# A change to a kernel

A Trainium2 kernel in Tile for eight cores. Each change is traced through the code before it is run; then its result is given, and at the end why.

## The inputs

From the reference program:

~~~python
D_MODEL = 2048
BATCH = 1
SEQ = 256
DEPTH = 1
CHUNK = 64
MIX_WIDTH = D_MODEL
RET_HEADS = 4
RET_DIM = MIX_WIDTH // 2 // RET_HEADS
RET_WIDTH = RET_HEADS * RET_DIM
ATT_Q_HEADS = 16
ATT_KV_HEADS = 2
ATT_GROUP = ATT_Q_HEADS // ATT_KV_HEADS
ATT_DIM = (MIX_WIDTH - RET_WIDTH) // ATT_Q_HEADS
ATT_WIDTH = ATT_Q_HEADS * ATT_DIM
ATT_KV_WIDTH = ATT_KV_HEADS * ATT_DIM
WINDOW = 128
WINDOW_CHUNKS = WINDOW // CHUNK
D_FF = 5632
CONV_WIDTH = 3
RET_ROT_BASE = 10000.0
EPS = 1e-6
IN_WIDTH = 4 * RET_WIDTH + ATT_WIDTH + 2 * ATT_KV_WIDTH
N_MOD = 6
kernel_name = "hybrid_retention_swa_convglu_adaln"
_drawn_inputs = setup_float32
def setup_float32(seed: int = 0) -> dict:
    key = jax.random.key(0)
    ks = jax.random.split(key, 20)
    f32 = jnp.float32
    n = lambda k, shape, s: jax.random.normal(k, shape, f32) * s
    return {
        "x": n(ks[0], (BATCH, SEQ, D_MODEL), 1.0),
        "c": n(ks[1], (BATCH, D_MODEL), 1.0),
        "w_ada": n(ks[2], (DEPTH, D_MODEL, N_MOD * D_MODEL), 0.5 * D_MODEL ** -0.5),
        "b_ada": n(ks[3], (DEPTH, N_MOD * D_MODEL), 0.02),
        "g_mix": 1.0 + n(ks[4], (DEPTH, D_MODEL), 0.05),
        "w_in": n(ks[5], (DEPTH, D_MODEL, IN_WIDTH), D_MODEL ** -0.5),
        "b_in": n(ks[6], (DEPTH, IN_WIDTH), 0.02),
        "sinks": n(ks[7], (DEPTH, ATT_Q_HEADS), 1.0),
        "w_out": n(ks[8], (DEPTH, MIX_WIDTH, D_MODEL), MIX_WIDTH ** -0.5),
        "g_ffn": 1.0 + n(ks[9], (DEPTH, D_MODEL), 0.05),
        "w_up": n(ks[10], (DEPTH, D_MODEL, 2 * D_FF), D_MODEL ** -0.5),
        "w_conv": n(ks[11], (DEPTH, CONV_WIDTH, D_FF), CONV_WIDTH ** -0.5),
        "b_conv": n(ks[12], (DEPTH, D_FF), 0.02),
        "w_down": n(ks[13], (DEPTH, D_FF, D_MODEL), D_FF ** -0.5),
        "w_final_ada": n(ks[14], (D_MODEL, 2 * D_MODEL), 0.5 * D_MODEL ** -0.5),
        "b_final_ada": n(ks[15], (2 * D_MODEL,), 0.02),
        "g_final": 1.0 + n(ks[16], (D_MODEL,), 0.05),
    }
def setup_float32(seed=0):
    import zlib
    import numpy as np
    out = dict(_drawn_inputs(seed))
    spreads = {}
    factors = {'g_mix': 4.289, 'b_in': 6.597, 'sinks': 8.0, 'g_ffn': 3.695, 'b_conv': 8.0}
    for name, (base, spread) in spreads.items():
        noise = np.random.default_rng([zlib.crc32(name.encode()), seed]).standard_normal(out[name].shape)
        drawn = base * np.exp(spread * noise) if base else spread * noise
        out[name] = __import__('jax').numpy.asarray(drawn.astype(out[name].dtype))
    for name, factor in factors.items():
        out[name] = (out[name] * factor).astype(out[name].dtype)
    return out
def setup_inputs():
    return {k: jnp.asarray(v).astype(jnp.bfloat16) for k, v in setup_float32(0).items()}
~~~

## The kernel

This version passes the check below.

~~~python
import contextlib
import numpy as np
import ml_dtypes
import concourse.bass as bass
import concourse.tile as tile
from concourse import mybir
from concourse.kernels.custom_comms.operand import get_peer_info
from concourse.libnrt import ArmIdentity
from concourse.replica_groups import get_cc_xor_peer_info
F32 = mybir.dt.float32
BF = mybir.dt.bfloat16
AF = mybir.ActivationFunctionType
ALU = mybir.AluOpType
AX = mybir.AxisListType
EIGHT = ("core_a", "core_b", "hbm")
EPS = 1e-6
def input_shard_spec():
    return {
        "g_mix": (None, EIGHT),
        "g_ffn": (None, EIGHT),
        "g_final": (EIGHT,),
        "w_out": (None, None, EIGHT),
        "w_conv": (None, None, EIGHT),
        "b_conv": (None, EIGHT),
        "w_down": (None, EIGHT, None),
    }
def _tables():
    bf = ml_dtypes.bfloat16
    t = {}
    pos = np.arange(256, dtype=np.float64)
    freq = 10000.0 ** (-np.linspace(0.0, 1.0, 128))
    ang = freq[:, None] * pos[None, :]
    t["rot"] = np.stack([np.cos(ang), np.sin(ang)], axis=1).astype(bf)
    D = np.zeros((8, 128, 3, 128), np.float32)
    a = np.arange(128)
    for pid in range(8):
        h = pid // 2
        lg = np.log(1.0 - 2.0 ** (-5.0 - h))
        for b, (s0, t0) in enumerate([(0, 0), (0, 128), (128, 128)]):
            s = (s0 + a)[:, None]
            tt = (t0 + a)[None, :]
            ok = (s // 64) <= (tt // 64)
            D[pid, :, b, :] = np.where(ok, np.exp(lg * np.abs(tt - s)) / 16.0, 0.0)
    t["D"] = D.astype(bf)
    sel = np.zeros((8, 128, 128), np.float32)
    for pid in range(8):
        h = pid // 4
        for o in range(128):
            sel[pid, 64 * h + o % 64, o] = 1.0
    t["sel"] = sel.astype(bf)
    t["idb"] = np.eye(128, dtype=np.float32).astype(bf)
    t["idf"] = np.eye(128, dtype=np.float32)
    return t
def kernel(tc, ins, outs):
    nc = tc.nc
    G = [list(range(8))]
    out = outs[0]
    T = _tables()
    dt_rot = nc.inline_tensor(T["rot"], name="t_rot")
    dt_D = nc.inline_tensor(T["D"], name="t_D")
    dt_sel = nc.inline_tensor(T["sel"], name="t_sel")
    dt_idb = nc.inline_tensor(T["idb"], name="t_idb")
    dt_idf = nc.inline_tensor(T["idf"], name="t_idf")
    pid = nc.partition_id()
    p2 = pid % 2
    j = pid // 2
    stack = contextlib.ExitStack()
    stack.enter_context(tc.manual_schedule())
    sb = stack.enter_context(tc.sbuf_pool(name="sb", bufs=1))
    wk = stack.enter_context(tc.sbuf_pool(name="wk", bufs=2))
    adw = stack.enter_context(tc.sbuf_pool(name="adw", bufs=24))
    ps = stack.enter_context(tc.psum_pool(name="ps", bufs=1))
    def bank(shape, name, dt, tag, bufs):
        t = ps.tile([128, 512 * (4 // mybir.dt.size(dt))], dt, name=name, tag=tag, bufs=bufs)
        n = int(np.prod(shape[1:]))
        v = t[0 : shape[0], 0:n]
        return v if len(shape) == 2 else v.rearrange("p (a b) -> p a b", a=shape[1])
    def acc(shape, name, dt=F32):
        return bank(shape, name, dt, "acc", 5)
    def ms(shape, name, dt=F32):
        return bank(shape, name, dt, "ms", 2)
    W = 132
    KT = [128] * 5 + [64]
    own = 256 * pid
    off = [256 * j + 1024 * p2, 4096 + 256 * j - 2048 * p2, 5120 - p2 * (2048 - 256 * j)]
    def agbuf(name):
        return sb.tile([128, 8 * 2 * W], BF, name=name, tag="ag", bufs=8)
    inflight = []
    def wdma(out, in_, depth=4, after=None):
        d = nc.sync.dma_start(out=out, in_=in_)
        if after is not None:
            tc.add_manual_dep(
                d.ins,
                after.ins.name,
                mybir.DependencyInfo(mybir.DependencyClass.Sync, mybir.DependencyReason.DATA),
                reason="an exchange goes first",
            )
        if len(inflight) >= depth:
            tc.add_manual_dep(
                d.ins,
                inflight[-depth].ins.name,
                mybir.DependencyInfo(mybir.DependencyClass.Sync, mybir.DependencyReason.DATA),
                reason="few loads in flight",
            )
        inflight.append(d)
    wdn5 = sb.tile([128, 2048], BF, name="wdn5")
    cT = sb.tile([128, 16], BF, name="cT")
    nc.sync.dma_start(out=cT[:], in_=ins["c"][0, :].rearrange("(p k) -> p k", p=128))
    xr = [agbuf(f"xr{h}") for h in range(2)]
    def x_load(h):
        wdma(out=xr[h][:, 0:2048], in_=ins["x"][0, 128 * h : 128 * h + 128, :])
    idb = sb.tile([128, 128], BF, name="idb")
    nc.scalar.dma_start(out=idb[:], in_=dt_idb[:, :])
    idf = sb.tile([128, 128], F32, name="idf")
    nc.scalar.dma_start(out=idf[:], in_=dt_idf[:, :])
    negh = sb.tile([128, 1], F32, name="negh")
    onesf = sb.tile([128, 128], F32, name="onesf")
    vrow = sb.tile([65, 2560], BF, name="vrow")
    nc.vector.memset(vrow[32:33, 2112:2176], 0.0)
    voff = {}
    cur = {0: 0, 32: 0, 64: 0}
    def vload(name, src, n, a=None, pr=0, eng=None):
        o = cur[pr]
        voff[name] = (pr, o)
        dst = vrow[pr : pr + 1, o : o + n]
        if a is not None:
            dst = dst.rearrange("o (a b) -> o a b", a=a)
        (eng or nc.gpsimd).dma_start(out=dst, in_=src)
        cur[pr] += n
    vload(
        "b_ada", ins["b_ada"][0:1, :].rearrange("o (a b) -> o a b", a=6)[:, :, bass.ds(own, 256)], 1536, 6
    )
    vload("g_mix", ins["g_mix"][0:1, :], 256)
    nc.gpsimd.memset(negh[:], -0.5)
    nc.gpsimd.memset(onesf[:], 1.0)
    gsall = sb.tile([128, 8, 2], F32, name="gsall")
    shall = sb.tile([128, 8, 2], F32, name="shall")
    bufs1 = [agbuf(f"ag{i}") for i in range(6)]
    ss2all = [sb.tile([128, 8, 1], F32, name=f"ss2all{h}") for h in range(2)]
    qx = [sb.tile([128, 2, 128], BF, name=f"qx{h}") for h in range(2)]
    cst1 = contextlib.ExitStack()
    x2p = sb.tile([128, 8, 64], F32, name="x2p")
    x2t = sb.tile([128, 8, 64], F32, name="x2t")
    cc = cst1.enter_context(
        tc.collective(replica_groups=G, shared_outs=[gsall[:], shall[:], *[t[:] for t in (*qx, *ss2all, *bufs1)]], sems=10)
    )
    sems = list(cc.sems)
    for s in range(3):
        vload(f"b_in{s}", ins["b_in"][0:1, bass.ds(off[s], 256)], 256)
    wada = ins["w_ada"][0].rearrange("(p k) n -> p k n", p=128)
    wfin = ins["w_final_ada"].rearrange("(p k) n -> p k n", p=128)
    adaw = {}
    def ada_load(m, between=()):
        adaw[m] = []
        for q in range(4):
            if q < len(between):
                between[q]()
            t = adw.tile([128, 4, 256], BF, name=f"ada{m}_{q}", tag="w2k")
            src, c0 = (wada, m * 2048) if m < 6 else (wfin, (m - 6) * 2048)
            wdma(out=t[:], in_=src[:, 4 * q : 4 * q + 4, bass.ds(c0 + own, 256)])
            adaw[m].append(t)
    rot = sb.tile([128, 2, 256], BF, name="rot")
    Dt = sb.tile([128, 3, 128], BF, name="Dt")
    sel = sb.tile([128, 128], BF, name="sel")
    win = {}
    winv = ins["w_in"][0].rearrange("(k p) n -> p k n", p=128)
    def win_load(s, qs):
        for q in qs:
            t = adw.tile([128, 4, 256], BF, name=f"win{s}_{q}", tag="w2k")
            wdma(out=t[:], in_=winv[:, 4 * q : 4 * q + 4, bass.ds(off[s], 256)], depth=4)
            win[s, q] = t
    sinkr = sb.tile([1, 4], BF, name="sinkr")
    x_load(0)
    x_load(1)
    ada_load(1)
    win_load(0, range(2))
    ada_load(0)
    win_load(0, range(2, 4))
    wdma(out=rot[:], in_=dt_rot[:, :, :])
    win_load(2, range(4))
    wdma(out=sel[:], in_=dt_sel[bass.ds(pid, 1)].rearrange("o p t -> p (o t)"))
    win_load(1, range(4))
    wdma(out=Dt[:], in_=dt_D[bass.ds(pid, 1)].rearrange("o p b t -> p (o b) t"))
    ada_load(2)
    ada_load(4)
    wout = []
    for q in range(4):
        t = adw.tile([128, 4, 256], BF, name=f"wout{q}", tag="w2k")
        wdma(out=t[:], in_=ins["w_out"][0].rearrange("(k p) n -> p k n", p=128)[:, 4 * q : 4 * q + 4, :])
        wout.append(t)
    ada_load(3)
    GW = [384, 320]
    G0 = [0, 384]
    wup = {}
    wupv = ins["w_up"][0].rearrange("(k p) n -> p k n", p=128)
    for g in range(2):
        for q in range(8):
            wup[g, q] = sb.tile([128, 2, 2, GW[g]], BF, name=f"wup{g}_{q}")
    def wup_load(pieces, after=None):
        for g, q, ab in pieces:
            wdma(
                out=wup[g, q][:, :, ab, :],
                in_=wupv[:, 2 * q : 2 * q + 2, bass.ds(5632 * ab + G0[g] + 704 * pid, GW[g])],
                depth=4 if g == 0 else 5,
                after=after,
            )
            after = None
    wpieces = [(g, q, ab) for g in range(2) for q in range(8) for ab in range(2)]
    def gather(dst, src, rep="R p c -> S p R c"):
        r = sems.pop(0)
        inc = cc.remote_dma_broadcast_einops(dst, src, remote_sem=r, repeat=rep)
        cc.wait_inc(r, inc, acquire=[dst])
    def msggather(msg, buf):
        gather(buf[:].bitcast(F32).rearrange("p (r c) -> p r c", r=8), msg[:].rearrange("p c f -> p (c f)").bitcast(F32))
        return buf[:].rearrange("p (r c f) -> p r c f", r=8, c=2)
    def pairsend(h):
        r = sems.pop(0)
        for arm in tc.SwitchCoreId([mybir.EngineType.Pool], n=128):
            peer = get_cc_xor_peer_info(arm.logical, 1)
            cc.remote_dma(
                qx[h][:],
                rq[h][:],
                remote_sem=r,
                pid=peer.peer_pid,
                routing_id=peer.peer_routing_id,
                dma_engine_mask=peer.peer_dma_mask,
            )
        cc.wait_inc(r, peer.peer_dma_mask.bit_count(), acquire=[qx[h][:]])
    TK = [(0, 128), (128, 64), (192, 64)]
    def alltoall(dst, src):
        r = sems.pop(0)
        inc = cc.remote_dma_broadcast_einops(dst, src, remote_sem=r, rearrange="R p S f -> S p R f")
        cc.wait_inc(r, inc, acquire=[dst])
    def halfgather(src, buf):
        dst = buf[:, 0:2048].rearrange("p (r c f) -> p r c f", r=8, c=2)
        gather(dst, src, "R p c f -> S p R c f")
        return dst
    oneb = sb.tile([128, 1], BF, name="oneb")
    nc.vector.memset(oneb[:], 1.0)
    warmt = sb.tile([128, 256], BF, name="warmt")
    nc.vector.memset(warmt[:], 0.0)
    vcol = sb.tile([128, 64], F32, name="vcol")
    nc.vector.memset(vcol[:], 0.0)
    maskl = sb.tile([128, 64], BF, name="maskl")
    maskr = sb.tile([128, 64], BF, name="maskr")
    nc.vector.memset(maskl[:], 0.0)
    nc.vector.memset(maskr[:], 0.0)
    for r in (0, 64):
        nc.vector.memset(maskl[r : r + 1, :], 1.0)
        nc.vector.memset(maskr[r : r + 1, :], -1e30)
    onesb = sb.tile([128, 128], BF, name="onesb")
    nc.vector.memset(onesb[:], 1.0)
    onesrow = sb.tile([1, 128], BF, name="onesrow")
    nc.vector.memset(onesrow[:], 1.0)
    s2t = sb.tile([128, 2, 320], BF, name="s2t")
    glu = sb.tile([128, 6, 256], BF, name="glu")
    warmps = ps.tile([128, 512], F32, name="warmps", tag="warm", bufs=1)
    def warm(n):
        for _ in range(n):
            nc.tensor.matmul(warmps[:, 0:256], warmt[:, 0:128], warmt[:], start=True, stop=True)
    cth = sb.tile([128, 16], F32, name="cth")
    nc.scalar.activation(cth[:], cT[:], AF.Tanh, scale=0.5)
    cact2 = sb.tile([128, 16], F32, name="cact2")
    nc.vector.scalar_tensor_tensor(out=cact2[:], in0=cth[:], scalar=1.0, in1=cT[:], op0=ALU.add, op1=ALU.mult)
    cact = sb.tile([128, 16], BF, name="cact")
    nc.vector.tensor_scalar(out=cact[:], in0=cact2[:], scalar1=0.5, scalar2=None, op0=ALU.mult)
    hT = sb.tile([128, 16, 258], BF, name="hT", tag="hx")
    ss1 = sb.tile([128, 4], F32, name="ss1")
    xo = sb.tile([128, 2, 256], BF, name="xo")
    lo, hi = slice(0, 1024), slice(1024, 2048)
    rr1 = [sb.tile([128, 1], F32, name=f"rr_1{h}") for h in range(2)]
    def x_stats(h):
        x = xr[h][:, 0:2048]
        nc.scalar.activation(wdn5[:, lo], x[:, lo], AF.Square, accum_out=ss1[:, 2 * h : 2 * h + 1])
        nc.vector.tensor_tensor_reduce(
            out=wdn5[:, hi], in0=x[:, hi], in1=x[:, hi], scale=1.0, scalar=0.0, op0=ALU.mult, op1=ALU.add,
            accum_out=ss1[:, 2 * h + 1 : 2 * h + 2],
        )
        nc.scalar.copy(out=xo[:, h, :], in_=xr[h][:, bass.ds(own, 256)])
        v = sb.tile([128, 1], F32, name=f"rv_1{h}")
        nc.vector.tensor_tensor(out=v[:], in0=ss1[:, 2 * h : 2 * h + 1], in1=ss1[:, 2 * h + 1 : 2 * h + 2], op=ALU.add)
        nc.vector.tensor_scalar(out=v[:], in0=v[:], scalar1=1.0 / 2048, scalar2=EPS, op0=ALU.mult, op1=ALU.add)
        nc.gpsimd.tensor_tensor(out=rr1[h][:], in0=v[:], in1=negh[:], op=ALU.pow)
    def x_norm(h):
        x = xr[h][:, 0:2048]
        for s in (lo, hi):
            nc.vector.tensor_scalar(out=x[:, s], in0=x[:, s], scalar1=rr1[h][:], scalar2=None, op0=ALU.mult)
    def x_transpose(h, g):
        px = acc([128, 8, 128], f"px{h}{g}", BF)
        for k in range(8):
            kt = 8 * g + k
            nc.tensor.transpose(px[:, k, :], xr[h][:, 128 * kt : 128 * kt + 128], idb[:])
        cp = nc.scalar.copy if g else nc.vector.tensor_copy
        cp(out=hT[:, 8 * g : 8 * g + 8, 128 * h : 128 * h + 128], in_=px)
    def hscale():
        for k in range(16):
            v = hT[:, k, 0:256]
            gs = gsall[:, k // 2, k % 2 : k % 2 + 1]
            if k % 3 == 2:
                nc.scalar.activation(v, v, AF.Copy, scale=gs)
            else:
                nc.vector.tensor_scalar(out=v, in0=v, scalar1=gs, scalar2=None, op0=ALU.mult)
    warm(10)
    x_stats(0)
    vload("w_conv", ins["w_conv"][0:1].rearrange("o k f -> o (k f)"), 2112, pr=32)
    vload("b_conv", ins["b_conv"][0:1, :], 704, pr=64)
    x_stats(1)
    vload("g_ffn", ins["g_ffn"][0:1, :], 256, pr=64)
    vload("g_fin", ins["g_final"][:].rearrange("(o f) -> o f", o=1), 256, pr=64)
    vload(
        "b_fin",
        ins["b_final_ada"][:].rearrange("(o a b) -> o a b", o=1, a=2)[:, :, bass.ds(own, 256)],
        512,
        2,
        64,
    )
    nc.gpsimd.dma_start(out=sinkr[:], in_=ins["sinks"][0:1, bass.ds(4 * j, 4)])
    x_norm(0)
    x_norm(1)
    base = {0: 0, 32: 20, 64: 38}
    ccur = dict(base)
    pcol = {}
    def col(src, n=128):
        pr, src_ap = src
        c = ccur[pr]
        lc = c - base[pr]
        nc.tensor.matmul(pcol[pr][0:n, lc : lc + 1], src_ap, oneb[pr : pr + 1, 0:1], start=True, stop=True)
        ccur[pr] += 1
        return c
    def vsl(name, o, n=128):
        pr, v = voff[name]
        return pr, vrow[pr : pr + 1, v + o : v + o + n]
    def colcopy(pr, c0, c1):
        nc.vector.tensor_copy(out=vcol[:, c0:c1], in_=pcol[pr][:, c0 - base[pr] : c1 - base[pr]])
    C = {}
    def columns0():
        pcol[0] = ms([128, 20], "pcol0")
        for m in range(6):
            for ct in range(2):
                C["b_ada", m, ct] = col(vsl("b_ada", 256 * m + 128 * ct))
        for ct in range(2):
            C["g_mix", ct] = col(vsl("g_mix", 128 * ct))
        colcopy(0, 0, 14)
    def columns_in():
        pcol[0] = ms([128, 20], "pcoli")
        e = vsl("b_in0", 0, 256)[1].rearrange("o (c two) -> o two c", two=2)
        for eo in range(2):
            C["b_in", 0, eo] = col((0, e[:, eo, :]))
        for s in (1, 2):
            for ct in range(2):
                C["b_in", s, ct] = col(vsl(f"b_in{s}", 128 * ct))
        colcopy(0, 14, 20)
    sinkc = sb.tile([128, 4], F32, name="sinkc")
    nsink = sb.tile([128, 4], F32, name="nsink")
    wsum = sb.tile([128, 6], F32, name="wsum")
    cw = [20, 26, 32]
    def columns1():
        pcol[32] = ms([128, 20], "pcol32")
        for k in range(3):
            for f in range(6):
                C["w_conv", k, f] = col(vsl("w_conv", 704 * k + 128 * f))
        colcopy(32, 20, 38)
        nc.gpsimd.tensor_tensor(out=wsum[:], in0=vcol[:, 20:26], in1=vcol[:, 26:32], op=ALU.add)
        nc.gpsimd.tensor_tensor(out=wsum[:], in0=wsum[:], in1=vcol[:, 32:38], op=ALU.add)
    def columns2():
        pcol[64] = ms([128, 20], "pcol64")
        for f in range(6):
            C["b_conv", f] = col(vsl("b_conv", 128 * f))
        for m in range(2):
            for ct in range(2):
                C["b_ada", 6 + m, ct] = col(vsl("b_fin", 256 * m + 128 * ct))
        for nm in ("g_ffn", "g_fin"):
            for ct in range(2):
                C[nm, ct] = col(vsl(nm, 128 * ct))
        colcopy(64, 38, 52)
        psk = ms([128, 4], "psk")
        nc.tensor.matmul(psk[:], onesrow[:], sinkr[:], start=True, stop=True)
        nc.vector.tensor_copy(out=sinkc[:], in_=psk[:])
        nc.vector.tensor_scalar(out=nsink[:], in0=psk[:], scalar1=-1.0, scalar2=None, op0=ALU.mult)
    mod = sb.tile([128, 16], F32, name="mod")
    def ada(m):
        ada_mod(m, ada_mm(m))
    def ada_mm(m, pm=None, ks=range(16)):
        if pm is None:
            pm = ms([128, 2], f"pm{m}")
        for k in ks:
            for ct in range(2):
                nc.tensor.matmul(
                    pm[:, ct : ct + 1],
                    adaw[m][k // 4][:, k % 4, 128 * ct : 128 * ct + 128],
                    cact[:, k : k + 1],
                    start=k == 0 and ct == 0,
                    stop=k == 15 and ct == 1,
                )
        return pm
    def ada_mod(m, pm):
        c0 = C["b_ada", m, 0]
        nc.vector.tensor_tensor(out=mod[:, 2 * m : 2 * m + 2], in0=pm, in1=vcol[:, c0 : c0 + 2], op=ALU.add)
    def gscale(m, gname):
        t = sb.tile([128, 2], F32, name=f"gs{m}")
        c0 = C[gname, 0]
        nc.vector.scalar_tensor_tensor(
            out=t[:], in0=mod[:, 2 * m : 2 * m + 2], scalar=1.0, in1=vcol[:, c0 : c0 + 2], op0=ALU.add, op1=ALU.mult
        )
        return t
    def rstd_a(ssum, name, scale):
        n = ssum.shape[1]
        v = sb.tile([128, n], F32, name=f"rv_{name}")
        nc.vector.tensor_scalar(out=v[:], in0=ssum, scalar1=scale, scalar2=EPS, op0=ALU.mult, op1=ALU.add)
        r = sb.tile([128, n], F32, name=f"rr_{name}")
        for i in range(n):
            nc.gpsimd.tensor_tensor(out=r[:, i : i + 1], in0=v[:, i : i + 1], in1=negh[:], op=ALU.pow)
        return r
    def rstd_b(r, name, lhs, dst):
        d = wk.tile([128, 2, 128], BF, name=f"rd_{name}", tag="rd")
        nc.vector.tensor_scalar(out=d[:, 0, :], in0=idb[:], scalar1=r, scalar2=None, op0=ALU.mult)
        nc.vector.scalar_tensor_tensor(out=d[:, 1, :], in0=idb[:], scalar=r, in1=d[:, 0, :], op0=ALU.mult, op1=ALU.subtract)
        pb = ms([128, 128], f"pb_{name}")
        for i in range(2):
            nc.tensor.matmul(pb[:], lhs[:], d[:, i, :], start=i == 0, stop=i == 1)
        nc.scalar.copy(out=dst, in_=pb[:])
    columns0()
    warm(16)
    pm1 = ada_mm(1, None, range(8))
    x_transpose(0, 0)
    ada_mm(1, pm1, range(8, 12))
    x_transpose(0, 1)
    ada_mm(1, pm1, range(12, 16))
    ada_mod(1, pm1)
    gs1 = gscale(1, "g_mix")
    gather(gsall[:], gs1[:])
    x_transpose(1, 0)
    x_transpose(1, 1)
    columns_in()
    columns1()
    nc.gpsimd.memset(s2t[:, :, 0:64], 0.0)
    nc.gpsimd.memset(glu[64:128, 5, :], 0.0)
    hscale()
    bias1 = sb.tile([128, 6], F32, name="bias1")
    def proj_banks(s):
        return [acc([128, 257], f"pj{s}{o}") for o in range(2)]
    def wcol(s, k, o):
        w = win[s, k // 4][:, k % 4, :]
        if s == 0:
            return w.rearrange("p (c two) -> p two c", two=2)[:, o, :]
        return w[:, 128 * o : 128 * o + 128]
    def proj(s, ks, pp, n=257):
        for k in ks:
            for o in range(2):
                nc.tensor.matmul(pp[o][:, 0:n], wcol(s, k, o), hT[:, k, 0:n], start=k == 0, stop=k == 15)
    def proj_sh(s):
        psh = ms([128, 2], f"psh{s}")
        for k in range(16):
            for o in range(2):
                nc.tensor.matmul(
                    psh[:, o : o + 1], wcol(s, k, o), hT[:, k, 256:257], start=k == 0 and o == 0, stop=k == 15 and o == 1
                )
        proj_bias(s, psh)
    def proj_bias(s, src):
        c0 = C["b_in", s, 0]
        nc.vector.tensor_tensor(out=bias1[:, 2 * s : 2 * s + 2], in0=src, in1=vcol[:, c0 : c0 + 2], op=ALU.add)
    def proj_ev(s, pp):
        c0 = C["b_in", s, 0]
        b = bias1[:, 2 * s : 2 * s + 2]
        dst = s1t[:, :, 0:256] if s == 1 else s2t[:, :, 64:320]
        for o in range(2):
            nc.vector.tensor_tensor(out=b[:, o : o + 1], in0=pp[o][:, 256:257], in1=vcol[:, c0 + o : c0 + o + 1], op=ALU.add)
        nc.vector.tensor_scalar(out=dst[:, 0, :], in0=pp[0][:, 0:256], scalar1=b[:, 0:1], scalar2=None, op0=ALU.add)
        nc.scalar.activation(dst[:, 1, :], pp[1][:, 0:256], AF.Identity, bias=b[:, 1:2])
    def rb_b(rb, n):
        return rb[:].unsqueeze(1).to_broadcast([128, n, 128])
    rq = [sb.tile([128, 2, 128], BF, name=f"rq{h}") for h in range(2)]
    def seg0(h, p):
        tok = slice(128 * h, 128 * h + 128)
        ua = wk.tile([128, 2, 128], F32, name=f"ua{h}", tag="ua")
        ub = wk.tile([128, 2, 128], F32, name=f"ub{h}", tag="ub")
        for u, z in ((ua, 0), (ub, 1)):
            for o in range(2):
                nc.vector.scalar_tensor_tensor(
                    out=u[:, o, :], in0=p[o][:, tok], scalar=bias1[:, o : o + 1], in1=rot[:, o ^ z, tok], op0=ALU.add, op1=ALU.mult
                )
        nc.vector.tensor_tensor(out=rq[h][:, 0, :], in0=ua[:, 0, :], in1=ua[:, 1, :], op=ALU.subtract)
        nc.vector.tensor_tensor(out=rq[h][:, 1, :], in0=ub[:, 0, :], in1=ub[:, 1, :], op=ALU.add)
    s1t = sb.tile([128, 2, 256], BF, name="s1t")
    warm(4)
    p0 = proj_banks(0)
    proj(0, range(8), p0, 256)
    ada(0)
    gather(shall[:], mod[:, 0:2])
    proj(0, range(8, 16), p0, 256)
    xT = sb.tile([128, 2, 256], BF, name="xT")
    nc.gpsimd.memset(wdn5[64:128, :], 0.0)
    nc.vector.tensor_copy(out=hT[:, :, 256], in_=shall[:].rearrange("p r c -> p (r c)"))
    proj_sh(0)
    columns2()
    pp2 = proj_banks(2)
    proj(2, range(16), pp2)
    seg0(0, p0)
    pairsend(0)
    seg0(1, p0)
    pairsend(1)
    p1 = proj_banks(1)
    proj(1, range(6), p1)
    proj_ev(2, pp2)
    vn = sb.tile([128, 2, 256], BF, name="vn")
    kd = sb.tile([128, 320], BF, name="kd")
    vw = sb.tile([128, 4, 64], BF, name="vw")
    both = [sb.tile([128, 2, 2, 128], BF, name=f"both{h}") for h in range(2)]
    mixm = [sb.tile([128, 2, 128], BF, name=f"mixm{h}") for h in range(2)]
    S, st, po, pro, pss = {}, {}, {}, {}, {}
    wk2 = {}
    def wt(shape, dt, name, h):
        t = wk.tile(shape, dt, name=f"{name}{h}", tag=name)
        wk2[name, h] = t
        return t
    gg = [sb.tile([128, 2, 128], F32, name=f"gg{h}") for h in range(2)]
    def att_common():
        pk = ms([128, 320], "pk")
        nc.tensor.matmul(pk[:], sel[:], s2t[:, 0, :], start=True, stop=True)
        nc.scalar.copy(out=kd[:], in_=pk[:])
        pv = ms([128, 4, 64], "pvw")
        for c_ in range(4):
            nc.tensor.matmul(pv[:, c_, :], s2t[:, 1, 64 * c_ : 64 * c_ + 128], sel[:, 0:64], start=True, stop=True)
        nc.vector.tensor_copy(out=vw[:], in_=pv[:])
    def ret_gate(h):
        g = s2t[:, :, 64 + 128 * h : 192 + 128 * h]
        tg = wk.tile([128, 2, 128], BF, name=f"tg{h}", tag="tg")
        nc.scalar.activation(tg[:], g, AF.Tanh, scale=0.5)
        nc.vector.scalar_tensor_tensor(out=gg[h][:], in0=tg[:], scalar=1.0, in1=g, op0=ALU.add, op1=ALU.mult)
    def ret_scores():
        pst = acc([128, 3, 128], "pst")
        for i, (sblk, h) in enumerate([(0, 0), (0, 1), (1, 1)]):
            for eo in range(2):
                nc.tensor.matmul(
                    pst[:, i, :],
                    rq[sblk][:, eo, :],
                    qx[h][:, eo, :],
                    start=eo == 0,
                    stop=eo == 1,
                )
        st[0] = pst
    def ret_decay():
        t = sb.tile([128, 3, 128], BF, name="STt")
        nc.vector.tensor_tensor(out=t[:], in0=st[0][:], in1=Dt[:], op=ALU.mult)
        st[0] = t
    def att_scores(h):
        S[h] = [acc([128, 2, 128], f"S{h}{hb}") for hb in range(2)]
        for ct in range(2):
            for hb in range(2):
                rows = slice(64 * hb, 64 * hb + 64)
                for cc_ in range(2):
                    c_ = 2 * h + cc_
                    masked = c_ == 0
                    nc.tensor.matmul(
                        S[h][hb][64 * cc_ : 64 * cc_ + 64, ct, :],
                        s1t[rows, ct, 64 * c_ : 64 * c_ + 64],
                        kd[rows, 64 * c_ : 64 * c_ + 128],
                        start=True,
                        stop=not masked,
                    )
                    if masked:
                        nc.tensor.matmul(S[h][hb][0:64, ct, 0:64], maskl[rows, :], maskr[rows, :], start=False, stop=True)
    def vnat(h):
        tok = slice(128 * h, 128 * h + 128)
        pvn = ms([128, 256], f"pvn{h}", BF)
        for ct in range(2):
            nc.tensor.transpose(pvn[:, 128 * ct : 128 * ct + 128], s1t[:, ct, tok], idb[:])
        nc.scalar.copy(out=vn[:, h, :], in_=pvn[:])
    def att_max(h):
        mx = wt([128, 2, 2], F32, "mx", h)
        for hb in range(2):
            nc.vector.tensor_reduce(out=mx[:, :, hb], in_=S[h][hb][:], axis=AX.X, op=ALU.max)
        ngm = wt([128, 4], F32, "ngm", h)
        nc.vector.scalar_tensor_tensor(
            out=ngm[:], in0=mx[:].rearrange("p a b -> p (a b)"), scalar=-0.125, in1=nsink[:], op0=ALU.mult, op1=ALU.min
        )
        es = wt([128, 4], F32, "es", h)
        nc.vector.tensor_tensor(out=es[:], in0=sinkc[:], in1=ngm[:], op=ALU.add)
    def att_exp(h):
        P = wt([128, 4, 128], BF, "P", h)
        den = wt([128, 4], F32, "den", h)
        ngm, es = wk2["ngm", h], wk2["es", h]
        nc.scalar.activation(es[:], es[:], AF.Exp)
        for hh in range(4):
            nc.scalar.activation(
                P[:, hh, :], S[h][hh % 2][:, hh // 2, :], AF.Exp, scale=0.125, bias=ngm[:, hh : hh + 1], accum_out=den[:, hh : hh + 1]
            )
    def att_den(h):
        den, es = wk2["den", h], wk2["es", h]
        nc.vector.tensor_tensor(out=den[:], in0=den[:], in1=es[:], op=ALU.add)
        rden = wt([128, 4], F32, "rden", h)
        nc.vector.reciprocal(rden[:], den[:])
    def att_norm(h, hs=range(4)):
        P, rden = wk2["P", h], wk2["rden", h]
        for hh in hs:
            nc.vector.tensor_scalar(out=P[:, hh, :], in0=P[:, hh, :], scalar1=rden[:, hh : hh + 1], scalar2=None, op0=ALU.mult)
    def att_tr(h):
        P = wk2["P", h]
        pT = ms([128, 4, 128], f"pT{h}", BF)
        for hh in range(4):
            nc.tensor.transpose(pT[:, hh, :], P[:, hh, :], idb[:])
        wk2["pT", h] = pT
    def att_trcp(h):
        PT = wt([128, 4, 128], BF, "PT", h)
        nc.vector.tensor_copy(out=PT[:], in_=wk2["pT", h])
    def att_pv(h):
        PT = wk2["PT", h]
        po = acc([128, 2, 128], f"po{h}")
        for hh in range(4):
            for cc_ in range(2):
                hb = hh % 2
                nc.tensor.matmul(
                    po[64 * hb : 64 * hb + 64, hh // 2, 64 * cc_ : 64 * cc_ + 64],
                    vw[:, 2 * h + cc_, :],
                    PT[:, hh, 64 * cc_ : 64 * cc_ + 64],
                    start=True,
                    stop=True,
                )
        nc.scalar.copy(out=both[h][:, 0], in_=po[:])
    ssr = sb.tile([128, 2], F32, name="ssr")
    def ret_out(h):
        if h == 0:
            pro[0] = acc([128, 2, 256], "pro")
        p = pro[0][:, h, :]
        blocks = [(0, 0)] if h == 0 else [(0, 1), (1, 2)]
        for i, (sblk, b) in enumerate(blocks):
            nc.tensor.matmul(p, st[0][:, b, :], vn[:, sblk, :], start=i == 0, stop=i == len(blocks) - 1)
    def ret_sq(h):
        p = pro[0][:, h, :]
        sq = wk.tile([128, 256], BF, name=f"rsq{h}", tag="rsq")
        nc.scalar.activation(sq[:], p, AF.Square, accum_out=ssr[:, h : h + 1])
    def ret_norm(h):
        v = sb.tile([128, 1], F32, name=f"rov{h}")
        r = sb.tile([128, 1], F32, name=f"ror{h}")
        nc.vector.tensor_scalar(out=v[:], in0=ssr[:, h : h + 1], scalar1=4.0 / 256, scalar2=4.0 * EPS, op0=ALU.mult, op1=ALU.add)
        nc.gpsimd.tensor_tensor(out=r[:], in0=v[:], in1=negh[:], op=ALU.pow)
        wk2["r", h] = r
    def ret_on(h):
        att_pv(h)
        on = wk.tile([128, 256], BF, name=f"on{h}", tag="on")
        nc.vector.tensor_scalar(out=on[:], in0=pro[0][:, h, :], scalar1=wk2["r", h][:], scalar2=None, op0=ALU.mult)
        p = ms([128, 2, 128], f"pon{h}", BF)
        for ct in range(2):
            nc.tensor.transpose(p[:, ct, :], on[:, 128 * ct : 128 * ct + 128], idb[:])
        wk2["pon", h] = p
    def ret_fin(h):
        nc.vector.tensor_tensor(out=both[h][:, 1], in0=wk2["pon", h], in1=gg[h][:], op=ALU.mult)
    mixop = {}
    def mixsend(h):
        mixop[h] = nc.vector.tensor_copy(out=mixm[h][:], in_=both[h][:, bass.ds(p2, 1)].rearrange("p o c t -> p (o c) t"))
        return halfgather(mixm[h][:], bufs1[2 + h])
    x2 = sb.tile([128, 2, 256], F32, name="x2")
    m2 = [None, None]
    msg2 = [sb.tile([128, 2, W], BF, name=f"msg2_{h}") for h in range(2)]
    for h in range(2):
        nc.gpsimd.memset(msg2[h][:, :, 128:W], 0.0)
    def wup_mm(h, g, ks=range(16), banks=None):
        N = 129 if h == 0 else 128
        nb = 3 if g == 0 else 2
        pa, pb = banks or (acc([128, 3, W], f"pa{h}{g}"), acc([128, 3, W], f"pbb{h}{g}"))
        for k in ks:
            w = wup[g, k // 2]
            r = m2[h][:, k // 2, k % 2, 0:N]
            for i in range(3):
                l = w[:, k % 2, 0, 128 * i : 128 * i + 128] if (g == 0 or i < 2) else wtail[:, k, :]
                nc.tensor.matmul(pa[:, i, 0:N], l, r, start=k == 0 and i == 0, stop=k == 15 and i == 2)
                if i < nb:
                    nc.tensor.matmul(
                        pb[:, i, 0:N], w[:, k % 2, 1, 128 * i : 128 * i + 128], r, start=k == 0 and i == 0, stop=k == 15 and i == nb - 1
                    )
        return pa, pb
    def xscale(h, gs2):
        t = wk.tile([128, 2, 128], F32, name=f"xts{h}", tag="ua")
        for ct in range(2):
            nc.scalar.activation(t[:, ct, :], pxo[:, ct, 128 * h : 128 * h + 128], AF.Copy, scale=gs2[:, ct : ct + 1])
        return t
    def outproj(h, mixall, xts):
        tok = slice(128 * h, 128 * h + 128)
        msg = msg2[h]
        ps_ = [acc([128, 128], f"pw{h}{o}") for o in range(2)]
        for o in range(2):
            for i in range(16):
                R, ct = i // 2, i % 2
                k = (R // 2) * 2 + ct + (0 if R % 2 else 8)
                nc.tensor.matmul(ps_[o], wout[k // 4][:, k % 4, 128 * o : 128 * o + 128], mixall[:, R, ct, :], start=i == 0, stop=i == 15)
            mixop[2 + h] = nc.vector.scalar_tensor_tensor(
                out=msg[:, o, 0:128], in0=ps_[o], scalar=gtgs[:, o : o + 1], in1=xts[:, o, :], op0=ALU.mult, op1=ALU.add
            )
        m2[h] = msggather(msg, bufs1[4 + h])
        sq = wk.tile([128, 2, 128], BF, name=f"sq2{h}", tag="rsq2")
        for ct in range(2):
            nc.vector.scalar_tensor_tensor(
                out=x2[:, ct, tok], in0=ps_[ct], scalar=mod[:, 4 + ct : 5 + ct], in1=xT[:, ct, tok], op0=ALU.mult, op1=ALU.add
            )
            nc.scalar.activation(sq[:, ct, :], x2[:, ct, tok], AF.Square)
        return sq
    def sumsq2(h, sq):
        pss = ms([128, 1], f"pss2{h}")
        for ct in range(2):
            nc.tensor.matmul(pss[:], sq[:, ct, :], oneb[:], start=ct == 0, stop=ct == 1)
        ss = sb.tile([128, 1], F32, name=f"ss2{h}")
        nc.vector.tensor_copy(out=ss[:], in_=pss[:])
        gather(ss2all[h][:], ss[:])
    def step(*gens):
        for g in gens:
            next(g, None)
    att_common()
    ret_gate(0)
    ret_gate(1)
    proj(1, range(6, 16), p1)
    ret_scores()
    proj_ev(1, p1)
    att_scores(0)
    vnat(0)
    ret_decay()
    vnat(1)
    att_max(0)
    att_scores(1)
    ret_out(0)
    ret_out(1)
    att_exp(0)
    ret_sq(0)
    att_max(1)
    warm(4)
    ada_mm(2, warmps[:, 256:258])
    ada_mm(4, warmps[:, 260:262])
    pxo = ms([128, 2, 256], "pxo", BF)
    for h in range(2):
        for ct in range(2):
            nc.tensor.transpose(pxo[:, ct, 128 * h : 128 * h + 128], xo[:, h, 128 * ct : 128 * ct + 128], idb[:])
    ret_sq(1)
    att_exp(1)
    att_den(0)
    att_norm(0, (0, 1))
    ret_norm(0)
    att_norm(0, (2, 3))
    ret_norm(1)
    warm(3)
    att_tr(0)
    att_trcp(0)
    warm(4)
    ret_on(0)
    att_den(1)
    att_norm(1, (0, 1))
    ret_fin(0)
    mixA = mixsend(0)
    wup_load(wpieces[0:2], mixop[0])
    att_norm(1, (2, 3))
    warm(4)
    att_tr(1)
    ada_mod(2, warmps[:, 256:258])
    ada_mod(4, warmps[:, 260:262])
    warm(2)
    att_trcp(1)
    ret_on(1)
    gs2 = gscale(4, "g_ffn")
    gtgs = sb.tile([128, 2], F32, name="gtgs")
    nc.vector.tensor_tensor(out=gtgs[:], in0=gs2[:], in1=mod[:, 4:6], op=ALU.mult)
    ret_fin(1)
    mixB = mixsend(1)
    wup_load(wpieces[2:5], mixop[1])
    warm(2)
    ada_mm(3, warmps[:, 264:266])
    warm(2)
    ada_mod(3, warmps[:, 264:266])
    nc.vector.tensor_copy(out=msg2[0][:, :, 128], in_=mod[:, 6:8])
    xts0 = xscale(0, gs2)
    nc.scalar.copy(out=xT[:], in_=pxo[:])
    xts1 = xscale(1, gs2)
    silu1 = sb.tile([128, 1], F32, name="silu1")
    nc.scalar.activation(silu1[:], negh[:], AF.Silu)
    sqA = outproj(0, mixA, xts0)
    wup_load(wpieces[5:], mixop[2])
    wdn = {}
    for hh in range(2):
        for k in range(6):
            src = ins["w_down"][0, 128 * k : 128 * k + KT[k], 1024 * hh : 1024 * hh + 1024]
            if k == 5:
                wdma(out=wdn5[0:64, 1024 * hh : 1024 * hh + 1024], in_=src)
                wdn[k, hh] = wdn5[:, 1024 * hh : 1024 * hh + 1024]
            else:
                t = adw.tile([128, 4, 256], BF, name=f"wdn{k}_{hh}", tag="w2k")
                v = t[:].rearrange("p a b -> p (a b)")
                wdma(out=v, in_=src)
                wdn[k, hh] = v
    ada_load(5)
    ada_load(7)
    ada_load(6)
    sqB = outproj(1, mixB, xts1)
    sumsq2(0, sqA)
    banks0 = wup_mm(0, 0, range(8))
    sumsq2(1, sqB)
    x2pv = x2p[:].rearrange("p s (c t) -> p c s t", c=2)
    for t0, n in TK:
        a = t0 // 8
        for ct in range(2):
            nc.vector.tensor_copy(
                out=x2pv[:, ct, :, a : a + n // 8], in_=x2[:, ct, t0 : t0 + n].rearrange("p (s t) -> p s t", s=8)
            )
    cst1.close()
    wtail = sb.tile([128, 16, 128], BF, name="wtail", tag="hx", padded_shape=[128, 16, 258])
    abuf = sb.tile([128, 6, 258], BF, name="abuf")
    biasu = sb.tile([128, 12], F32, name="biasu")
    cst = sb.tile([128, 6], F32, name="cst")
    rb2 = [sb.tile([128, 128], F32, name=f"rb2_{h}") for h in range(2)]
    def late_views():
        pt_, rt_, yt_ = [[agbuf(f"{nm}{h}") for h in range(2)] for nm in ("part", "red", "yall")]
        def cut3(t, r):
            v = [t[0][:, 0:2048], t[1][:, 0:1024], t[1][:, 1024:2048]]
            return [a.rearrange("p (r f) -> p r f", r=8) for a in v]
        part, red = cut3(pt_, 8), cut3(rt_, 8)
        yall = [
            yt_[0][:, 0:2048].rearrange("p (r c) -> p r c", r=8),
            yt_[1][0:64, 0:2048].rearrange("p (r c) -> p r c", r=8),
            agbuf("yall2")[0:64, 0:2048].rearrange("p (r c) -> p r c", r=8),
        ]
        return part, yall, red
    def wup_ev(h, g, pa, pb):
        tok = slice(128 * h, 128 * h + 128)
        nb = 3 if g == 0 else 2
        f0 = 3 * g
        if h == 0:
            nc.vector.tensor_copy(out=biasu[:, f0 : f0 + nb], in_=pa[:, 0:nb, 128])
            nc.vector.tensor_copy(out=biasu[:, 6 + f0 : 6 + f0 + nb], in_=pb[:, 0:nb, 128])
            if g == 1:
                nc.vector.tensor_copy(out=biasu[0:64, 5:6], in_=pa[0:64, 2, 128:129])
                nc.vector.tensor_copy(out=biasu[0:64, 11:12], in_=pa[64:128, 2, 128:129])
            for pr, fs in [(128, slice(f0, f0 + 3))] if g == 0 else [(128, slice(3, 5)), (64, slice(5, 6))]:
                nc.vector.tensor_tensor(out=cst[0:pr, fs], in0=biasu[0:pr, fs], in1=wsum[0:pr, fs], op=ALU.mult)
                nc.vector.tensor_tensor(out=cst[0:pr, fs], in0=cst[0:pr, fs], in1=vcol[0:pr, 38 + fs.start : 38 + fs.stop], op=ALU.add)
                for z in range(2):
                    nc.vector.tensor_scalar(out=abuf[0:pr, fs, z], in0=biasu[0:pr, fs], scalar1=-1.0, scalar2=None, op0=ALU.mult)
        rb = rb2[h]
        bb = wk.tile([128, 3, 128], F32, name=f"bb{h}{g}", tag="bb")
        at = slice(2 + 128 * h, 130 + 128 * h)
        nc.vector.tensor_tensor(out=abuf[:, f0 : f0 + nb, at], in0=pa[:, 0:nb, 0:128], in1=rb_b(rb, nb), op=ALU.mult)
        if g == 1:
            nc.vector.tensor_tensor(out=abuf[0:64, 5, at], in0=pa[0:64, 2, 0:128], in1=rb[0:64, :], op=ALU.mult)
            nc.vector.tensor_tensor(out=bb[0:64, 2, :], in0=pa[64:128, 2, 0:128], in1=rb[64:128, :], op=ALU.mult)
        nc.vector.tensor_tensor(out=bb[:, 0:nb, :], in0=pb[:, 0:nb, 0:128], in1=rb_b(rb, nb), op=ALU.mult)
        cv = wk.tile([128, 3, 128], F32, name=f"cv{h}{g}", tag="cv")
        a0 = 128 * h
        for i in range(3):
            f, pr = f0 + i, KT[f0 + i]
            nc.scalar.activation(
                cv[0:pr, i, :],
                abuf[0:pr, f, a0 + 2 : a0 + 130],
                AF.Identity,
                scale=vcol[0:pr, cw[2] + f : cw[2] + f + 1],
                bias=cst[0:pr, f : f + 1],
            )
        for i in range(3):
            f, pr = f0 + i, KT[f0 + i]
            for k in (1, 0):
                nc.vector.scalar_tensor_tensor(
                    out=cv[0:pr, i, :],
                    in0=abuf[0:pr, f, a0 + k : a0 + k + 128],
                    scalar=vcol[0:pr, cw[k] + f : cw[k] + f + 1],
                    in1=cv[0:pr, i, :],
                    op0=ALU.mult,
                    op1=ALU.add,
                )
            nc.scalar.activation(cv[0:pr, i, :], cv[0:pr, i, :], AF.Silu)
        for i in range(3):
            f, pr = f0 + i, KT[f0 + i]
            nc.vector.scalar_tensor_tensor(
                out=glu[0:pr, f, tok], in0=bb[0:pr, i, :], scalar=biasu[0:pr, 6 + f : 7 + f], in1=cv[0:pr, i, :], op0=ALU.add, op1=ALU.mult
            )
    tmask = sb.tile([128, 16], F32, name="tmask")
    nc.vector.tensor_reduce(out=tmask[:], in_=idf[:].rearrange("p (t a) -> p t a", a=8), axis=AX.X, op=ALU.add)
    def rstd2(h):
        s = wk.tile([128, 1], F32, name=f"sm_2{h}", tag="sm")
        nc.vector.tensor_reduce(out=s[:], in_=ss2all[h][:].rearrange("p r o -> p (r o)"), axis=AX.X, op=ALU.add)
        return rstd_a(s[:], f"2{h}", 1.0 / 2048)
    ra = rstd2(0)
    banks1 = wup_mm(1, 0, range(8))
    rbb = rstd2(1)
    wup_mm(0, 0, range(8, 16), banks0)
    rstd_b(ra[:], "20", onesb, rb2[0][:])
    rstd_b(rbb[:], "21", onesb, rb2[1][:])
    wup_ev(0, 0, *banks0)
    for q in range(8):
        nc.gpsimd.tensor_copy(out=wtail[:, 2 * q : 2 * q + 2, :].rearrange("p k (a f) -> p k a f", a=2), in_=wup[1, q][:, :, :, 256:320])
    wup_mm(1, 0, range(8, 16), banks1)
    wup_ev(1, 0, *banks1)
    pab = wup_mm(0, 1)
    wup_ev(0, 1, *pab)
    pab = wup_mm(1, 1)
    wup_ev(1, 1, *pab)
    part, yall, red = late_views()
    hgall = sb.tile([128, 8, 2], F32, name="hgall")
    fmall = sb.tile([128, 8, 4], F32, name="fmall")
    fm = sb.tile([128, 4], F32, name="fm")
    cst2 = contextlib.ExitStack()
    cc = cst2.enter_context(tc.collective(replica_groups=G, shared_outs=[*yall, *red, hgall[:], fmall[:], x2t[:]], sems=9))
    sems = list(cc.sems)
    alltoall(x2t[:], x2p[:])
    def wdown(c, qd):
        t0, n = TK[c]
        p = acc([128, 4, n], f"pd{c}{qd}")
        early = c == 0 and qd == 0
        order = [(i, k) for k in range(6) for i in range(4)] if early else [(i, k) for i in range(4) for k in range(6)]
        for i, k in order:
            o = 4 * qd + i
            nc.tensor.matmul(
                p[:, i, :],
                wdn[k, o // 8][:, 128 * (o % 8) : 128 * (o % 8) + 128],
                glu[:, k, t0 : t0 + n],
                start=k == 0 and (not early or i == 0),
                stop=k == 5 and (not early or i == 3),
            )
        src = p[:].rearrange("p o (s t) -> p o s t", s=8)
        dst = part[c].rearrange("p s (o t) -> p o s t", o=16)[:, 4 * qd : 4 * qd + 4]
        if c == 2:
            h4 = hgall[:, 2 * qd : 2 * qd + 2, :].rearrange("p r c -> p (r c)")
            if qd < 3:
                for i in range(4):
                    nc.scalar.activation(dst[:, i], src[:, i], AF.Copy, scale=h4[:, i : i + 1])
                return
            nc.vector.tensor_tensor(
                out=dst, in0=src, in1=h4.unsqueeze(2).unsqueeze(3).to_broadcast([128, 4, 8, n // 8]), op=ALU.mult
            )
        else:
            cp = nc.vector.tensor_copy if qd % 2 == 0 and c else nc.scalar.copy
            cp(out=dst, in_=src)
    fsb = sb.tile([128, 256], F32, name="fsb")
    def fshift():
        fb = wk.tile([128, 3, 128], F32, name="fb", tag="cv")
        src = fmall[:, :, 2:4]
        for e in range(2):
            nc.gpsimd.tensor_copy(
                out=fb[:, e, :].rearrange("p (t a) -> p t a", a=8), in_=src[:, :, e].unsqueeze(1).to_broadcast([128, 16, 8])
            )
        yield
        pf = acc([128, 2, 128], "pf")
        for e in range(2):
            nc.tensor.matmul(pf[:, e, :], fb[:, e, :], idf[:], start=True, stop=True)
        nc.scalar.copy(out=fsb[:], in_=pf[:].rearrange("p e c -> p (e c)"))
    yop = {}
    def final(c):
        t0, n = TK[c]
        n8 = n // 8
        x3 = sb.tile([128, 16, n8], F32, name=f"x3{c}")[:]
        x3s = sb.tile([128, 2, n], BF, name=f"x3s{c}")
        sq = sb.tile([128, 16, n8], BF, name=f"sq3{c}")
        junk = sb.tile([n, 16, n8], BF, name=f"junk{c}")
        x2v = x2t[:].rearrange("p r (c t) -> p (r c) t", c=2)[:, :, t0 // 8 : t0 // 8 + n8]
        if c < 2:
            rs = wk.tile([128, 3, 128], F32, name=f"rs{c}", tag="cv")[:].rearrange("p a b -> p (a b)")[:, 0 : 2 * n]
            nc.vector.tensor_reduce(out=rs, in_=red[c].rearrange("p r f -> p f r"), axis=AX.X, op=ALU.add)
            yield
            rs = rs.rearrange("p (o t) -> p o t", o=16)
            hgb = hgall[:].rearrange("p r c -> p (r c)").unsqueeze(2).to_broadcast([128, 16, n8])
            nc.vector.tensor_tensor(out=x3, in0=rs, in1=hgb, op=ALU.mult)
            nc.vector.tensor_tensor(out=x3, in0=x3, in1=x2v, op=ALU.add)
        else:
            x3 = acc([128, 16, n8], f"pr{c}")
            p = x3.rearrange("p o t -> p (o t)")
            nc.tensor.matmul(x3, idf[:], x2v, start=True, stop=False)
            yield
            for R in range(8):
                nc.tensor.matmul(p, idb[:], red[c][:, R, :], start=False, stop=R == 7)
        yield
        nc.scalar.activation(sq[:], x3, AF.Square)
        yield
        gsb = fmall[:, :, 0:2].rearrange("p a e -> p e a").unsqueeze(2).to_broadcast([128, 2, n8, 8])
        nc.vector.tensor_tensor(
            out=x3s[:].rearrange("p e (t a) -> p e t a", a=8),
            in0=x3.rearrange("p (a e) t -> p e t a", e=2),
            in1=gsb,
            op=ALU.mult,
        )
        yield
        pss = ms([n, 16, n8], f"pss3{c}")
        nc.tensor.matmul(pss.rearrange("p o t -> p (o t)"), onesb[:, 0:n], sq[:].rearrange("p o t -> p (o t)"), start=True, stop=True)
        pt = ms([n, 256], f"pt3{c}", BF)
        for e in range(2):
            nc.tensor.transpose(pt[:, 128 * e : 128 * e + 128], x3s[:, e, :], idb[:])
        yield
        sm = sb.tile([n, 1], F32, name=f"sm3{c}")
        nc.vector.tensor_tensor_reduce(
            out=junk[:],
            in0=pss,
            in1=tmask[0:n, 0:n8].unsqueeze(1).to_broadcast([n, 16, n8]),
            scale=1.0 / 2048,
            scalar=EPS,
            op0=ALU.mult,
            op1=ALU.add,
            accum_out=sm[:],
        )
        nc.gpsimd.tensor_tensor(out=sm[:], in0=sm[:], in1=negh[0:n, :], op=ALU.pow)
        yield
        y = sb.tile([n, 256], BF, name=f"y{c}")
        yop[c] = nc.vector.scalar_tensor_tensor(out=y[:], in0=pt, scalar=sm[:], in1=fsb[0:n, :], op0=ALU.mult, op1=ALU.add)
        gather(yall[c], y[:])
        yield
        d = nc.sync.dma_start(
            out=out[0, t0 : t0 + n, :].rearrange("(r t) (a f) -> (t a) r f", t=n8, a=8), in_=yall[c]
        )
        if c == 0:
            tc.add_manual_dep(
                d.ins,
                yop[2].ins.name,
                mybir.DependencyInfo(mybir.DependencyClass.Sync, mybir.DependencyReason.DATA),
                reason="the last exchange goes first",
            )
    f0, f1, f2, fs = final(0), final(1), final(2), fshift()
    for qd in range(4):
        wdown(0, qd)
    alltoall(red[0], part[0])
    ada(5)
    gather(hgall[:], mod[:, 10:12])
    for qd in range(4):
        wdown(1, qd)
    alltoall(red[1], part[1])
    step(f0)
    ada(7)
    ada(6)
    gs3 = gscale(7, "g_fin")
    nc.vector.tensor_copy(out=fm[:, 0:2], in_=gs3[:])
    nc.vector.tensor_copy(out=fm[:, 2:4], in_=mod[:, 12:14])
    gather(fmall[:], fm[:])
    step(f0)
    wdown(2, 0)
    wdown(2, 1)
    step(f0, f1, fs, f0)
    wdown(2, 2)
    wdown(2, 3)
    alltoall(red[2], part[2])
    step(f0, fs, f2, f0, f1, f1, f1, f0, f1, f1, f1)
    for _ in range(6):
        step(f2)
    step(f0, f1, f2)
    cst2.close()
    stack.close()
~~~

## The check

Each version is built for the chip and then run in the instruction-level simulator with its race detector on. The run must end, and the outputs must be finite and agree with the reference within bounds. A version can fail by a data race, a semaphore race, a deadlock, NaN or inf, wrong values, a read of memory that it has not written, or a refusal by the build. The simulator fills memory that was never written with NaN and refuses most reads of bytes that still belong to an earlier tile. Tile gives a tile its slot at its first write; tiles of one tag take their slots in the order in which the code first writes them, while other ready work may be reordered; a deadlock over slots is found when the kernel is built.

## Change 1, to the kernel above

~~~diff
--- before.py
+++ after.py
@@ -889,10 +889,10 @@
     wup_ev(1, 1, *pab)
     part, yall, red = late_views()
     hgall = sb.tile([128, 8, 2], F32, name="hgall")
-    fmall = sb.tile([128, 8, 4], F32, name="fmall")
-    fm = sb.tile([128, 4], F32, name="fm")
+    fgall = sb.tile([128, 8, 2], F32, name="fgall")
+    fsall = sb.tile([128, 8, 2], F32, name="fsall")
     cst2 = contextlib.ExitStack()
-    cc = cst2.enter_context(tc.collective(replica_groups=G, shared_outs=[*yall, *red, hgall[:], fmall[:], x2t[:]], sems=9))
+    cc = cst2.enter_context(tc.collective(replica_groups=G, shared_outs=[*yall, *red, hgall[:], fgall[:], fsall[:], x2t[:]], sems=10))
     sems = list(cc.sems)
     alltoall(x2t[:], x2p[:])
     def wdown(c, qd):
@@ -926,7 +926,7 @@
     fsb = sb.tile([128, 256], F32, name="fsb")
     def fshift():
         fb = wk.tile([128, 3, 128], F32, name="fb", tag="cv")
-        src = fmall[:, :, 2:4]
+        src = fsall
         for e in range(2):
             nc.gpsimd.tensor_copy(
                 out=fb[:, e, :].rearrange("p (t a) -> p t a", a=8), in_=src[:, :, e].unsqueeze(1).to_broadcast([128, 16, 8])
@@ -936,7 +936,6 @@
         for e in range(2):
             nc.tensor.matmul(pf[:, e, :], fb[:, e, :], idf[:], start=True, stop=True)
         nc.scalar.copy(out=fsb[:], in_=pf[:].rearrange("p e c -> p (e c)"))
-    yop = {}
     def final(c):
         t0, n = TK[c]
         n8 = n // 8
@@ -963,7 +962,7 @@
         yield
         nc.scalar.activation(sq[:], x3, AF.Square)
         yield
-        gsb = fmall[:, :, 0:2].rearrange("p a e -> p e a").unsqueeze(2).to_broadcast([128, 2, n8, 8])
+        gsb = fgall[:].rearrange("p a e -> p e a").unsqueeze(2).to_broadcast([128, 2, n8, 8])
         nc.vector.tensor_tensor(
             out=x3s[:].rearrange("p e (t a) -> p e t a", a=8),
             in0=x3.rearrange("p (a e) t -> p e t a", e=2),
@@ -973,7 +972,7 @@
         yield
         pss = ms([n, 16, n8], f"pss3{c}")
         nc.tensor.matmul(pss.rearrange("p o t -> p (o t)"), onesb[:, 0:n], sq[:].rearrange("p o t -> p (o t)"), start=True, stop=True)
-        pt = ms([n, 256], f"pt3{c}", BF)
+        pt = acc([n, 256], f"pt3{c}", BF)
         for e in range(2):
             nc.tensor.transpose(pt[:, 128 * e : 128 * e + 128], x3s[:, e, :], idb[:])
         yield
@@ -991,19 +990,10 @@
         nc.gpsimd.tensor_tensor(out=sm[:], in0=sm[:], in1=negh[0:n, :], op=ALU.pow)
         yield
         y = sb.tile([n, 256], BF, name=f"y{c}")
-        yop[c] = nc.vector.scalar_tensor_tensor(out=y[:], in0=pt, scalar=sm[:], in1=fsb[0:n, :], op0=ALU.mult, op1=ALU.add)
+        nc.vector.scalar_tensor_tensor(out=y[:], in0=pt, scalar=sm[:], in1=fsb[0:n, :], op0=ALU.mult, op1=ALU.add)
         gather(yall[c], y[:])
         yield
-        d = nc.sync.dma_start(
-            out=out[0, t0 : t0 + n, :].rearrange("(r t) (a f) -> (t a) r f", t=n8, a=8), in_=yall[c]
-        )
-        if c == 0:
-            tc.add_manual_dep(
-                d.ins,
-                yop[2].ins.name,
-                mybir.DependencyInfo(mybir.DependencyClass.Sync, mybir.DependencyReason.DATA),
-                reason="the last exchange goes first",
-            )
+        nc.sync.dma_start(out=out[0, t0 : t0 + n, :].rearrange("(r t) (a f) -> (t a) r f", t=n8, a=8), in_=yall[c])
     f0, f1, f2, fs = final(0), final(1), final(2), fshift()
     for qd in range(4):
         wdown(0, qd)
@@ -1015,21 +1005,21 @@
     alltoall(red[1], part[1])
     step(f0)
     ada(7)
-    ada(6)
     gs3 = gscale(7, "g_fin")
-    nc.vector.tensor_copy(out=fm[:, 0:2], in_=gs3[:])
-    nc.vector.tensor_copy(out=fm[:, 2:4], in_=mod[:, 12:14])
-    gather(fmall[:], fm[:])
+    gather(fgall[:], gs3[:])
     step(f0)
     wdown(2, 0)
     wdown(2, 1)
-    step(f0, f1, fs, f0)
+    step(f0, f1)
     wdown(2, 2)
     wdown(2, 3)
     alltoall(red[2], part[2])
-    step(f0, fs, f2, f0, f1, f1, f1, f0, f1, f1, f1)
-    for _ in range(6):
-        step(f2)
+    ada(6)
+    gather(fsall[:], mod[:, 12:14])
+    step(f0, f1, f1, f0, f2, f0, f1, f1, f1)
+    step(fs, f2, fs)
+    step(f2, f2, f2, f2)
+    step(f0, f1, f2)
     step(f0, f1, f2)
     cst2.close()
     stack.close()
~~~

### Trace

1. The diff, hunk by hunk.
 - `fmall` [128,8,4] and `fm` [128,4] go. `fgall` and `fsall`, each [128,8,2] F32, come in pool `sb`; both join `shared_outs`, and `sems` goes from 9 to 10.
 - `fshift` reads `src = fsall` instead of columns 2:4 of `fmall`.
 - `yop` is removed.
 - `gsb` reads `fgall[:]`.
 - `pt` moves from tag `ms` (2 banks) to tag `acc` (5 banks).
 - The output DMA of c=0 loses its manual dependency on `yop[2]`.
 - `ada(6)` moves to after `alltoall(red[2], part[2])`. Two gathers replace one: `gs3[:]` into `fgall`, `mod[:, 12:14]` into `fsall`.
 - The `step` calls are rearranged.

2. Semaphores. Each `gather` or `alltoall` does one `sems.pop(0)`. In order the pops are x2t, red0, hgall, red1, fgall, red2, fsall, y0, y1, y2. That is ten pops against `sems=10`, so the list does not run dry and no semaphore serves two exchanges. The first collective also asked for 10 (gsall, shall, two pairsends, two halfgathers, two msggathers, two ss2 gathers). Closed.

3. Who writes the new buffers? `gather(fgall[:], gs3[:])` uses `"R p c -> S p R c"`: source [128,2], destination [128,8,2]. With eight senders every element is written. `gather(gsall[:], gs1[:])` has the same shapes and a source from the same `gscale`. `gather(fsall[:], mod[:, 12:14])` has the same form as `gather(hgall[:], mod[:, 10:12])`. `ada(6)` writes `mod[:, 12:14]` through `ada_mod(6, ...)` in the line just before, and no later line writes `mod`. Both destinations are in `shared_outs` and in `acquire=[dst]`. No byte is left unwritten.

4. Generators by hand. `final` has seven yields on either path, so eight advances: 1 reduce (or the x2 matmul), 2 scale and add (or the red matmuls), 3 Square, 4 `x3s`, 5 `pss` and `pt`, 6 `sm`, 7 `y` and its gather, 8 the output DMA. `fshift` needs two advances.
 - `step(f0)` after red1 gives f0#1; after the fgall gather, f0#2. `step(f0, f1)` gives f0#3 and f1#1.
 - `step(f0, f1, f1, f0, f2, f0, f1, f1, f1)` gives f0#4, f1#2, f1#3, f0#5, f2#1, f0#6, f1#4, f1#5, f1#6.
 - `step(fs, f2, fs)` gives fs#1, f2#2, fs#2.
 - `step(f2, f2, f2, f2)` gives f2#3 to f2#6.
 - The two closing `step(f0, f1, f2)` give #7 and #8 to all three.
 All output rows are stored, and nothing is left before `cst2.close()`.

5. Are reads placed after their writes in the code? f0#4 reads `fgall`, gathered before f0#2. f1#1 reads `red[1]`, already exchanged. f2#2 reads `red[2]`, whose alltoall precedes the long step. fs#1 reads `fsall`, gathered before that step. `fsb` is written at fs#2, and its first reader is f0#7. fs#2 preceding f0#7 rules out a late `fsb`.

6. `acc` slots, five banks. After the twelve `pd` tiles, the first writes are pt30 (f0#5), pr2 (f2#1), pt31 (f1#5), pf (fs#2), pt32 (f2#5). Can pt32 wait on a tile whose reader comes later? pt30 and pt31 live until #7 of their generators, which follow pt32 in the code. However, there are only five tiles after the last `pd`, and five slots. They succeed pd13, pd20, pd21, pd22 and pd23, each evacuated in its own `wdown`. Even with pt30, pt31, pr2 and pf all held, the fifth slot is free. No slot cycle.

7. `ms` slots, two banks: pm5, pm7, pm6, pss30, pss31, pss32. pm6 follows pm5, read by `ada_mod(5)`. pss30 follows pm7, read by `ada_mod(7)`. pss31 (f1#5) follows pm6, read in `ada(6)`. pss32 (f2#5) follows pss30, whose reader is f0#6, earlier in the code. With two `pss` live (pss31 and pss30), pss30 is read at f0#6 before pss31 is even written. Closed.

8. Could the accumulation of pr2 be damaged? `matmul(x3, idf[:], x2v, start=True, stop=False)` is issued at f2#1 and its `start=False` partners at f2#2; pss31 and the pt31 transposes run between. The Trainium skill's PSUM page states that `first_mm` clears bits over the bank it writes and that a 2-byte transpose clears the bits of its bank too. Sharing pr2's bank would therefore lose the sum. pt31 is a separate `acc` tile, and each `bank` tile is a full 2 KiB (`512 * (4 // size)` elements), so pt31 sits in another bank while pr2 is live. pf comes after f2#2 and has its own bank also.

9. Legality of `pt` in `acc`: [128,1024] BF is 2 KiB, the same as the F32 tile; `px` already takes this tag in BF. Output [n,128] per transpose covers even, aligned words. VectorE reads it with one PSUM input in `y` (`fsb` is SBUF), which the PSUM page allows. GpSimd's new operand is `fsall[:, :, e]`, in SBUF, [128,8], then broadcast to [128,16,8] as before; indexing a tile with an integer last index occurs at `hT[:, :, 256]`.

10. Tag `cv` in `wk`, two slots: the last `cv`, then rs0 (f0#1), rs1 (f1#1), fb (fs#1). fb takes rs0's slot, whose last read is the multiply at f0#2. Only planes 0 and 1 of `fb` are written, and only those are read. Closed.

11. Engine order and peers. GpSimd carries the pow of f0#6 and f1#6, then fs#1's copies, which need `fsall` from all peers. Each core emits its fsall send before those, and the data of that send comes from `ada(6)`, whose inputs are `adaw[6]` and `cact`. TensorE at fs#2 waits for `fb`, ScalarE for `pf`; neither feeds `fsall` or `red[2]`. The y gathers follow on every core in the same order. No circle across cores appears. `adaw[6]` tiles are the last allocated of `w2k`, so holding them longer blocks no load.

12. The removed dependency: did it order memory? `yop[2]` writes the tile y2, while the c=0 DMA reads `yall[0]`; the bytes differ. The real guard is `cc.wait_inc(r, inc, acquire=[dst])` with `dst = yall[0]`. The stated reason was "the last exchange goes first", a matter of timing. The three output DMAs write disjoint token ranges 0–127, 128–191, 192–255.

13. Space: 128 + 16 bytes per partition become 64 + 64, a decrease, also after padding.

14. Weighing. No fault was found. The riskiest new access is `pt` in the `acc` pool, held across pr2, pf and pt32; the count of five tiles over five slots after fully evacuated `pd` tiles closes it. Next is the late `fsall` read, closed by its gather with `acquire=[dst]` before fs#1 and by fs#2 before f0#7. The forecast is that the version passes.

Verdict before the run: it passes the check (chance of passing: 92 in 100).

### Result

The version passed the check.

## Why change 1 passed

A near version deadlocked:

~~~text
concourse.bass_interp.DeadlockException: Deadlock detected!
Tile pss32_2479 (needed by I-2480, InstMatmult from kernel.py::974) is waiting for a slot of tag 'ms' of pool 'ps' (bufs=2); all of that tag's slots are held by pt30_2441, pt31_2456.
If the tiles on a line above must be live at the same time, raise bufs= for their tag or give some of them another tag.
Core 0, ins I-2482, InstMatmult from kernel.py::977 deadlocked waiting for instruction I-2480, InstMatmult from kernel.py::974 to start in instruction I-2482
Core 0, ins I-2483, InstMatmult from kernel.py::977 deadlocked waiting for instruction I-2480, InstMatmult from kernel.py::974 to start in instruction I-2483
[cut]
~~~

From that version to this one:

~~~diff
--- before.py
+++ after.py
@@ -973,5 +973,5 @@
         pss = ms([n, 16, n8], f"pss3{c}")
         nc.tensor.matmul(pss.rearrange("p o t -> p (o t)"), onesb[:, 0:n], sq[:].rearrange("p o t -> p (o t)"), start=True, stop=True)
-        pt = ms([n, 256], f"pt3{c}", BF)
+        pt = acc([n, 256], f"pt3{c}", BF)
         for e in range(2):
             nc.tensor.transpose(pt[:, 128 * e : 128 * e + 128], x3s[:, e, :], idb[:])
~~~

The case is decided by a rule shown in the code and the message: a tile keeps its slot until its last reader, and `ms` has two. In the new order `pt30` and `pt31` are written at the fifth advance of `f0` and `f1`, but read by the `y` line only at their seventh, in the first of the two closing `step(f0, f1, f2)` calls. Between those points `f2` writes `pss32` at its fifth advance and reads it at its sixth.

In the near version `pt = ms(...)` put all of these in one tag. The message says so: `pss32` waits for a slot of `ms`, and both are held by `pt30` and `pt31`. The vector reduction reading `pss32` stands ahead of the `y` operations that would free them; that is the likely rest of the cycle, since the printed part names only matrix instructions.

With `pt = acc(...)`, `ms` ends with `pss30`, `pss31`, `pss32`, each read before its slot is needed again. `acc` receives `pt30`, `pr2`, `pt31`, `pf`, `pt32` after the last `pd` tile: five tiles for five slots, each left by a `pd` tile already evacuated.

The original kernel kept `pt` in `ms` safely, because its long `step` call took `f0` and `f1` through the seventh advance before `f2` reached its fifth.

On a chip. No chip run of this version is shown, and a pass in the simulator leaves that open.

The trace in hindsight. One statement is too narrow: step 11 gives `adaw[6]` and `cact` as the inputs of `ada(6)`, but `ada_mod(6, ...)` also reads the bias columns in `vcol`. `columns2` wrote those long before, so the conclusion stands. Steps 6 and 7 decided it. Step 6 lists the five `acc` tiles and sees that the readers of `pt30` and `pt31` come after `pt32` in the code; step 7 shows that without them `ms` turns over on `pss30`, `pss31`, `pss32`. Recounts agree: ten semaphores popped, eight advances for each `final`, two for `fshift`, and 144 bytes per partition replaced by 128. The pass settles, for the simulator, the later arrival of `fsall`, the PSUM bank sharing raised in step 8, and the removed dependency of step 12. Step 11's account of sends across cores rests partly on how the collective issues them, which is not printed.

To carry over. When interleaved stages are reordered so that a PSUM tile's reader moves behind another stage's first write, list the tag's first writes and last reads in the new order and check that the tiles alive together fit its slots.
